# A change to a kernel

A Trainium2 kernel in raw Bass. Each change is traced through the code before it is run; then its result is given, and at the end why.

## The inputs

From the reference program:

~~~python
D_MODEL = 1024
BATCH = 1
SEQ = 256
DEPTH = 1
CHUNK = 64
N_META = 16
Q_BLOCK = 128
EPS = 1e-6
GLA_HEADS = 4
GLA_DK = 64
GLA_DV = 128
GLA_GATE_RANK = 16
GLA_TAU = 16.0
GLA_QK = GLA_HEADS * GLA_DK
GLA_VW = GLA_HEADS * GLA_DV
MLA_HEADS = 4
MLA_Q_RANK = 256
MLA_KV_RANK = 128
MLA_NOPE = 128
MLA_ROPE = 64
MLA_V = 128
MLA_OUT = MLA_HEADS * MLA_V
ROPE_BASE = 10000.0
D_MIX = GLA_VW + MLA_OUT
IN_WIDTHS = (GLA_QK, GLA_QK, GLA_VW, GLA_VW, GLA_GATE_RANK, MLA_Q_RANK, MLA_KV_RANK, MLA_ROPE)
D_IN = sum(IN_WIDTHS)
N_GROUPS = 8
EXPERTS_PER_GROUP = 8
N_EXPERTS = N_GROUPS * EXPERTS_PER_GROUP
TOP_K = 2
D_EXPERT = 512
MOE_BLOCK = 128
DEPTH_2 = 2
N_MEM = 256
N_MIXERS = 2
D_MIX_2 = D_MODEL
XA_HEADS = 4
XA_HEAD_DIM = D_MODEL // 16
D_XA = XA_HEADS * XA_HEAD_DIM
D_TOK = D_MIX_2 - D_XA
CONV_WIDTH = 3
ML_HEADS = 4
ML_HEAD_DIM = D_TOK // ML_HEADS
ML_CHUNK = 64
QK_CONV_WIDTH = 4
D_FF = 256 * int(math.ceil(8 * D_MODEL / 3 / 256))
LN_EPS = 1e-5
def setup_inputs(seed=0):
    out = dict(first_inputs(seed))
    for name, value in second_inputs(seed + 1).items():
        if name != "x":
            out[name + "_2"] = value
    return out
def setup_inputs(seed=0):
    import zlib
    import numpy as np
    out = dict(_drawn_inputs(seed))
    spreads = {}
    factors = {'gla_out_norm': 17.936,
     'mla_q_norm': 5.203,
     'mla_kv_norm': 6.314,
     'router_group_b': 33.719,
     'router_expert_b': 21.985,
     'head_norm_g_2': 29.938,
     'gla_b_a': 3.688,
     'ffn_norm': 7.242}
    for name, (base, spread) in spreads.items():
        noise = np.random.default_rng([zlib.crc32(name.encode()), seed]).standard_normal(out[name].shape)
        drawn = base * np.exp(spread * noise) if base else spread * noise
        out[name] = __import__('jax').numpy.asarray(drawn.astype(out[name].dtype))
    for name, factor in factors.items():
        out[name] = (out[name] * factor).astype(out[name].dtype)
    return out
~~~

## The kernel

This version passes the check below. Parts that the changes do not touch are left out, as marked.

~~~python
import numpy as np
from contextlib import ExitStack
import concourse.bass as bass
from concourse import mybir
F32 = mybir.dt.float32
I32 = mybir.dt.int32
ALU = mybir.AluOpType
ACT = mybir.ActivationFunctionType
AX = mybir.AxisListType
P = 128
D = 1024
KD = D // P
S = 256
TT = S // P
# ... lines 15 to 28 left out
NG, EG, NE, DE = 8, 8, 64, 512
# ... lines 30 to 38 left out
SLOTS = 8
XCHUNKS = 3 * NE
XH, XD = 4, 64
NM = 256
# ... lines 43 to 65 left out
def mid(ap, n):
    return ap.unsqueeze(2).broadcast_to([ap.shape[0], ap.shape[1], n])
def rep(ap, n):
    return ap.unsqueeze(1).broadcast_to([ap.shape[0], n, ap.shape[1]])
# ... lines 70 to 94 left out
class Front:
    def __init__(self, K, M, E, Y):
        self.K, self.M, self.E, self.Y, self.nc, self.ps, self.dram = K, M, E, Y, K.nc, K.ps, K.dram
# ... lines 98 to 106 left out
        K, M, Y, ld, dram = self.K, self.M, self.Y, self.ld, self.dram
# ... lines 108 to 158 left out
    def tensor(self, pe):
        K, M, Y, ps, ld = self.K, self.M, self.Y, self.ps, self.ld
# ... lines 161 to 167 left out
        for n in range(WARM):
            pe.matmul(ps[:, 7, 0:P], K.ident[:, :], K.ident[:, :], start=True, stop=True)
        for t in range(TT):
            pe.wait_ge(self.v_u, t + 1)
            for k in range(KD):
                i = pe.transpose(ps[:, 2 * t + k // 4, (k % 4) * P:(k % 4 + 1) * P], K.u[:, t, k * P:(k + 1) * P], K.ident[:, :])
# ... lines 174 to 176 left out
        for k in range(KD):
            i = pe.transpose(ps[:, 4, k * META:(k + 1) * META], M.uM[:, k * P:(k + 1) * P], K.ident[0:META, 0:META])
        i.then_inc(self.turned, 1)
        for n in range(WARM // 2):
            pe.matmul(ps[:, 7, 0:P], K.ident[:, :], K.ident[:, :], start=True, stop=True)
# ... lines 182 to 245 left out
        for t in range(TT):
            for pair in range(2):
                pe.transpose(ps[:, 3, t * S + pair * P:t * S + (pair + 1) * P], M.ke[:, pair, META + t * P:META + (t + 1) * P], K.ident[:, :])
        for pair in range(2):
            i = pe.transpose(ps[:, 0, pair * P:(pair + 1) * P], M.kem[:, pair, :, :].rearrange("p j t -> p (j t)"), K.ident[:, :])
# ... lines 251 to 258 left out
        for t in range(TT):
            pe.wait_ge(self.a_mla, A_MLA["qn"] if t == 0 else A_MLA["vv"])
            for k in range(KD):
                i = pe.transpose(ps[:, 4 + 2 * t + k // 4, (k % 4) * P:(k % 4 + 1) * P], Y.mem[:, t, k * P:(k + 1) * P], K.ident[:, :])
# ... lines 263 to 296 left out
        def keys(half):
            for k in range(4 * half, 4 * half + 4):
                i = pe.matmul(ps[:, 0, NM:2 * NM], Y.wkv0[:, k, 0:P], Y.memT[:, k, :], start=(k == 0), stop=(k == KD - 1))
# ... lines 300 to 315 left out
        for qt in range(TT):
            pe.wait_ge(self.v_mla, V_MLA["p0"] if qt == 0 else V_MLA["p1"])
            for hh in range(MH):
                for kt in range(qt + 1):
                    b = 6 if qt == 0 else 1 + kt
                    pe.transpose(ps[:, b, hh * P:(hh + 1) * P], M.sc[:, qt * MH + hh, META + kt * P:META + (kt + 1) * P], K.ident[:, :])
                i = pe.transpose(ps[0:META, 7 if qt == 0 else 4, hh * P:(hh + 1) * P], M.sc[:, qt * MH + hh, 0:META], K.ident[:, :])
# ... lines 323 to 346 left out
        def turn_rows(t):
            pe.wait_ge(self.v_route, V_ROUTE["h0"] + 2 * t)
            for k in range(KD):
                i = pe.transpose(ps[:, 4 + 2 * t + k // 4, (k % 4) * P:(k % 4 + 1) * P], K.h[:, t, k::KD], K.ident[:, :])
# ... lines 351 to 378 left out
    def late_memory(self, pe, q):
        Y, ps = self.Y, self.ps
        if q == 1:
            pe.wait_ge(self.ld["kv"], 80)
            for x, w in enumerate((Y.wk10, Y.wk11)):
                for k in range(KD):
                    i = pe.matmul(ps[:, 7, x * NM:(x + 1) * NM], w[:, k, :], Y.memT[:, k, :], start=(k == 0), stop=(k == KD - 1))
        elif q == 3:
            for k in range(KD):
                i = pe.matmul(ps[:, 7, 0:NM], Y.wk00[:, k, :], Y.memT[:, k, :], start=(k == 0), stop=(k == KD - 1))
# ... lines 389 to 395 left out
        K, M, ps = self.K, self.M, self.ps
        pe.wait_ge(self.v_route, V_ROUTE["cmp"])
        pe.matmul(ps[0:1, 7, 0:OVER_QUADS * QUAD], K.ones[0:NE, 0:1], M.cmp[:, :], start=True, stop=True).then_inc(self.route, 1)
    def scalar(self, a):
        K, M, Y, ps, ld, dram = self.K, self.M, self.Y, self.ps, self.ld, self.dram
# ... lines 401 to 513 left out
        for par in range(2):
            a.activation(K.memk[0:64, 2 + par, :], ps[64 * par:64 * (par + 1), 0, NM:2 * NM], ACT.Copy)
# ... lines 516 to 521 left out
    def late_memory_out(self, a, q):
        K, ps = self.K, self.ps
        a.wait_ge(self.mem, 5 + q)
        if q == 3:
            for par in range(2):
                i = a.activation(K.memk[0:64, par, :], ps[64 * par:64 * (par + 1), 7, 0:NM], ACT.Copy)
# ... lines 528 to 533 left out
    def vector(self, v):
        K, M, ps, ld = self.K, self.M, self.ps, self.ld
# ... lines 536 to 550 left out
        for t in range(TT):
            for b in range(2):
                v.wait_ge(self.turned, 2 * t + b + 1)
                v.tensor_tensor(M.uT[:, 4 * b:4 * b + 4, META + t * P:META + (t + 1) * P], natural(t, b),
                                mid(M.mixg[:, 4 * b:4 * b + 4], P), ALU.mult).then_inc(self.v_ut, 1)
        v.wait_ge(self.turned, 5)
        v.tensor_tensor(M.uT[:, :, 0:META], ps[:, 4, 0:KD * META].rearrange("p (k n) -> p k n", k=KD),
                        mid(M.mixg[:, :], META), ALU.mult).then_inc(self.v_ut, 1)
# ... lines 559 to 599 left out
        v.tensor_tensor(M.rtc[:, :, :], rq, rep(M.cos[:, META:L], 2), ALU.mult)
        for n in range(4):
            here, there = slice(HR * n, HR * (n + 1)), slice(HR * (n ^ 1), HR * (n ^ 1) + HR)
            i = v.tensor_tensor(M.rtq[here, :, :], rq[there, :, :], rep(M.sin[there, META:L], 2), ALU.mult)
# ... lines 604 to 610 left out
        for n in range(NCH):
            v.wait_ge(self.gla, GLA["u1"] if n < 2 else GLA["u3"])
            if n:
                c(v.tensor_tensor(M.st[:, n, :, :], M.st[:, n - 1, :, :], u(n), ALU.add))
                i = v.tensor_tensor(M.st[:, n, :, :], M.st[:, n, :, :], mid(M.dec[:, :, n], DV), ALU.mult)
            else:
                i = v.tensor_tensor(M.st[:, n, :, :], u(n), mid(M.dec[:, :, n], DV), ALU.mult)
# ... lines 618 to 647 left out
        for t in range(TT):
# ... lines 649 to 652 left out
            for b in range(2):
                i = v.tensor_tensor(M.rT[:, 4 * b:4 * b + 4, t * P:(t + 1) * P],
                                    ps[:, 4 + 2 * t + b, :].rearrange("p (k n) -> p k n", k=4),
                                    mid(M.fng[:, 4 * b:4 * b + 4], P), ALU.mult)
# ... lines 657 to 675 left out
        for t in range(TT):
            c(v.tensor_tensor(M.e64[:, t, :].rearrange("p (g e) -> p g e", g=NG), M.lg[:, t, NG:NG + NE].rearrange("p (g e) -> p g e", g=NG),
                              mid(M.gh[:, t, :], EG), ALU.mult))
# ... lines 679 to 685 left out
        for t in range(TT):
            for dst, one in ((M.x1, M.h1), (M.x2, M.h2)):
                i = v.tensor_tensor(dst[:, t, :].rearrange("p (g e) -> p g e", g=NG), mid(M.gh[:, t, :], EG), rep(one[:, t, :], NG), ALU.mult)
# ... lines 689 to 698 left out
        v.tensor_tensor(M.pos[:, :, :], rank, rep(M.e32[:, :], TT), ALU.add)
# ... lines 700 to 703 left out
        c(v.tensor_tensor(K.slotq[:, :, :], rep(M.first[:, :, :].rearrange("p n t -> p (n t)"), QUADS), mid(K.iotaq[:, :], 2 * TT),
                          ALU.subtract))
    def marked(self, v, pos, slot):
        K, M = self.K, self.M
# ... lines 708 to 715 left out
    def bounds(self, v):
        K, M, ps = self.K, self.M, self.ps
        c = lambda i: K.vc(v, i)
        c(v.tensor_tensor(M.gtm[:, :, :], mid(M.cnt[:, :], RANKS - 1), rep(M.i32[:, 1:RANKS], NE), ALU.is_gt))
# ... lines 720 to 724 left out
        c(v.scalar_tensor_tensor(out=M.e64[:, :, :], in0=M.hot[:, :, :], scalar=1.0 / FAR, in1=rep(M.nb[:, :], TT), op0=ALU.mult, op1=ALU.mult))
# ... lines 726 to 728 left out
        c(v.tensor_tensor(M.e64[0:NE, 0, :], M.ends[0:NE, :], K.ident[0:NE, 0:NE], ALU.mult))
# ... lines 730 to 732 left out
        K, M, ps = self.K, self.M, self.ps
        v.wait_ge(self.route, ROUTE["be"])
        v.tensor_scalar(K.table[:, 0:OVER_QUADS * QUAD], ps[0:1, 7, 0:OVER_QUADS * QUAD], float(NE - 1), None, ALU.min).then_inc(self.v_route, 1)
    def gpsimd(self, g):
        K, M = self.K, self.M
        K.pc(g, g.memset(K.ident[:, :], 0.0))
        g.affine_select(out=K.ident[:, :], in_=K.ident[:, :], compare_op=ALU.not_equal, fill=1.0, base=0, pattern=[[-1, P]],
# ... lines 740 to 754 left out
        K.pc(g, g.affine_select(out=K.earlier[:, :], in_=K.ones[:, :], compare_op=ALU.is_gt, fill=0.0, base=0, pattern=[[1, P]],
                                channel_multiplier=-1))
# ... lines 757 to 776 left out
        g.tensor_tensor(M.rg[:, :, :], M.rg[:, :, :], mid(M.gg[:, :], S), ALU.mult).then_inc(self.masked, 1)
# ... lines 778 to 786 left out
class Experts:
# ... lines 788 to 790 left out
        self.K, self.E, self.N, self.X, self.nc, self.ps = K, E, N, X, K.nc, K.ps
# ... lines 792 to 810 left out
        K, E = self.K, self.E
# ... lines 812 to 846 left out
    def tensor(self, pe):
        K, E, N, ps = self.K, self.E, self.N, self.ps
# ... lines 849 to 854 left out
        def turn_mix():
            for t in range(TT):
                i = pe.transpose(ps[:, 6, t * P:(t + 1) * P], E.mix[:, t, :], K.ident[:, :])
# ... lines 858 to 886 left out
        def combine_half(x, m):
            for t in range(TT):
                pe.matmul(ps[:, 6 - 2 * t + m, :], E.mixT[:, x, t, :], E.y[:, m * 512:(m + 1) * 512], start=True, stop=True)\
                  .then_inc(self.c_mm, 1)
        def turn_hid():
            for f in range(4):
                i = pe.transpose(ps[:, 0, f * P:(f + 1) * P], E.hid[:, f::4], K.ident[:, :])
            return i
        def combine(x, t):
            for c in range(2):
                i = pe.matmul(ps[:, 6 - 2 * t + c, :], E.mixT[:, x, t, :], E.y[:, c * 512:(c + 1) * 512], start=True, stop=True)
# ... lines 898 to 915 left out
        for q in range(QUADS):
# ... lines 917 to 927 left out
            if q == 4:
                pe.wait_ge(self.ld_ln, 80)
                pe.wait_ge(self.front.v_route, V_ROUTE["table"])
                pe.transpose(ps[:, 7, 0:104], N.lnr[:, :], K.ident[0:104, 0:104])
                pe.transpose(ps[:, 7, 104:170], N.cqr[:, :], K.ident[0:66, 0:66]).then_inc(self.ln_mm, 1)
# ... lines 933 to 979 left out
    def scalar(self, a):
        K, E, N, ps, dram = self.K, self.E, self.N, self.ps, self.K.dram
        def mix_copy(x):
            return a.activation(E.mixT[:, x, :, :], ps[:, 6, 0:TT * P].rearrange("p (t n) -> p t n", t=TT), ACT.Copy)
# ... lines 984 to 1028 left out
        K, E, N, ps = self.K, self.E, self.N, self.ps
# ... lines 1030 to 1041 left out
    def vector(self, v):
        K, E, N, ps = self.K, self.E, self.N, self.ps
# ... lines 1044 to 1052 left out
        def gathered(x, b):
            return v.tensor_tensor(E.xT[:, x, 4 * b:4 * b + 4, :], ps[:, 4 + b, :].rearrange("p (k n) -> p k n", k=4),
                                   mid(E.fng[:, 4 * b:4 * b + 4], P), ALU.mult)
# ... lines 1056 to 1145 left out
def whole(K, M, E, N, X, Y, out):
    nc, ps, sem, dram, h = K.nc, K.ps, K.sem, K.dram, K.h
# ... lines 1148 to 1151 left out
    xs = {n: sem("x_" + n) for n in ("qx", "xs_mm", "xmax", "xp", "xt_mm", "xt_out", "share", "xy_mm", "xy_out")}
# ... lines 1153 to 1165 left out
    GQ = 2 * HH + XH * XD
# ... lines 1167 to 1181 left out
    with nc.Block() as block:
# ... lines 1183 to 1220 left out
        def _(pe):
            def fill(bank, count):
                for n in range(count):
                    pe.matmul(ps[:, bank, 0:P], K.ident[:, :], K.ident[:, :], start=True, stop=True)
            def turn(j, t):
                for b in range(2):
                    pe.wait_ge(s["zn"], 4 * j + 2 * t + b + 1)
                    for k in range(4):
                        i = pe.transpose(ps[:, turned_at(j, t) + b, k * P:(k + 1) * P], h[:, t, (4 * b + k) * P:(4 * b + k + 1) * P],
                                         K.ident[:, :])
# ... lines 1231 to 1237 left out
            def ffn(n, j):
                at, t0, t1 = AT_FFN[n], slice(0, P), slice(P, S)
                def product(c, p):
                    bank, lo = GU[p]
                    bank += 4 if c % 2 == 0 else 0
                    for which in range(2):
                        i = at + 2 * c + which
                        w, m = w8(i), N.sums[:, sum_slot(n, 2 * c + which), :, :].rearrange("p j (k f) -> p j k f", k=4)
                        for k in range(4):
                            a, b = {1: (w[:, k, 0:P], N.xT[:, k, t0]), 2: (w[:, 4 + k, 0:P], N.xT[:, 4 + k, t0]),
                                    3: (m[:, 3, k, :], N.xT[:, 4 + k, t1]), 4: (w[:, 4 + k, P:FC], N.xs[:, 3, k, :]),
                                    5: (m[:, 0, k, :], N.xs[:, 0, k, :]), 6: (m[:, 1, k, :], N.xs[:, 1, k, :]),
                                    7: (m[:, 2, k, :], N.xs[:, 2, k, :])}[p]
# ... lines 1251 to 1264 left out
                def mixed(c):
                    pe.wait_ge(s["sum"], FPOS * n + 2 * c + 2)
                    for p in (3, 5, 7, 6, 4):
                        if c == 0 and p == 5:
                            pe.wait_ge(s["tx"], n + 1)
                        product(c, p)
                def down(c, p):
                    i, q = at + 2 * NFC + c, c % 4
                    w, m = w2(i), N.sums[:, sum_slot(n, 2 * NFC + c), :, :]
                    a, b = {1: (N.hT[:, c, 0, :], w[:, 0, 0:512]), 2: (N.hT[:, c, 2, :], w[:, 1, 0:512]),
                            3: (N.hs[:, q, 3, :], w[:, 1, 512:D]), 4: (N.hT[:, c, 3, :], m[:, 3, :]),
                            5: (N.hs[:, q, 0, :], m[:, 0, :]), 6: (N.hs[:, q, 1, :], m[:, 1, :]), 7: (N.hs[:, q, 2, :], m[:, 2, :])}[p]
                    mm = pe.matmul(ps[:, DB[p], :], a, b, start=(c == 0), stop=(c == NFC - 1))
                    if p == 4:
                        mm.then_inc(s["spent"], 1)
                    elif c == NFC - 1:
                        mm.then_inc(s["bank"], 1)
                def wait_down(c):
                    wait_chunk(pe, at + 2 * NFC + c)
                    pe.wait_ge(s["sum"], FPOS * n + 2 * NFC + c + 1)
                    pe.wait_ge(s["hsum"], NFC * n + c + 1)
                if n == 0:
                    fill(2, 6)
                    turn(j, 0)
                    fill(2, 5)
                first_tile(j)
                plain(0)
                turn(j, 1)
                plain(1)
                both_tiles(j)
                mixed(0)
                mixed(1)
                for c in range(2, NFC):
                    plain(c)
                    mixed(c)
                pe.wait_ge(s["post"], NFC * n + NFC - 1)
                for c in range(2):
                    wait_down(c)
                    for p in (1, 2, 6, 5):
                        down(c, p)
                pe.wait_ge(s["post"], NFC * n + NFC)
                for c in range(2):
                    for p in (3, 7, 4):
                        down(c, p)
                for c in range(2, NFC - TAIL):
                    wait_down(c)
                    for p in (1, 2, 6, 5, 3, 7, 4):
                        down(c, p)
                for c in range(NFC - TAIL, NFC):
                    wait_chunk(pe, at + 2 * NFC + c)
                for p in (1, 2, 6, 5, 3, 7, 4):
                    for c in range(NFC - TAIL, NFC):
                        if p == 6:
                            wait_down(c)
                        if p == 4 and c == NFC - 1 and n < 3:
                            turn(j + 1, 0)
                        down(c, p)
            def group(i, bank):
                wait_chunk(pe, i)
                for f2 in range(2):
                    for k in range(KD):
                        mm = pe.matmul(ps[:, bank, f2 * S:(f2 + 1) * S], w8(i)[:, k, f2 * P:(f2 + 1) * P], N.xT[:, k, :],
                                       start=(k == 0), stop=(k == KD - 1))
                mm.then_inc(s["spent"], 1)
            def tile_group(i, bank, t):
                if t == 0:
                    wait_chunk(pe, i)
                for f2 in range(2):
                    for k in range(KD):
                        mm = pe.matmul(ps[:, bank, f2 * S + t * P:f2 * S + (t + 1) * P], w8(i)[:, k, f2 * P:(f2 + 1) * P],
                                       N.xT[:, k, t * P:(t + 1) * P], start=(k == 0), stop=(k == KD - 1))
                return mm
            def scores(layer):
                pe.wait_ge(xs["qx"], 2 * (layer + 1))
                for n in range(TT * XH):
                    t, hh = divmod(n, XH)
                    mm = pe.matmul(ps[:, 4 + n // 2, (n % 2) * NM:(n % 2 + 1) * NM], X.qx[64 * layer:64 * (layer + 1), hh, t * P:(t + 1) * P],
                                   K.memk[64 * layer:64 * (layer + 1), hh, :], start=True, stop=True)
                mm.then_inc(xs["xs_mm"], 1)
            def turn_p(layer):
# ... lines 1345 to 1352 stand in the diff
                for m2 in range(2):
                    for m in range(2):
                        for par in range(2):
                            hh = 2 * m2 + par
                            mm = pe.matmul(ps[XD * par:XD * (par + 1), 4, m2 * S:(m2 + 1) * S], K.memv[:, layer, m, hh * XD:(hh + 1) * XD],
                                           X.xpT[:, hh::XH, m, :], start=(m == 0), stop=(m == 1))
                mm.then_inc(xs["xy_mm"], 1)
            def out_part(at, n, t, m):
                for k2 in range(2):
                    mm = pe.matmul(yb(t, m), X.mixT[:, 2 * OUT_K[n] + k2, t * P:(t + 1) * P], w2(at + n)[:, k2, m * 512:(m + 1) * 512],
                                   start=(n == 0 and k2 == 0), stop=(n == 3 and k2 == 1))
                if t == 1 and m == 1:
                    mm.then_inc(s["spent"], 1)
                elif n == 3:
                    mm.then_inc(s["bank"], 1)
            def out_memory(at, layer):
                wait_chunk(pe, at)
                pe.wait_ge(xs["xy_out"], layer + 1)
                for t in range(TT):
                    for m in range(2):
                        out_part(at, 0, t, m)
            def out_rest(at, tail, j):
                for t in range(TT):
                    for m in range(2):
                        if t == 1 and m == 1:
                            turn(j, 0)
                        for n in range(1, 4):
                            if t == 0 and m == 0:
                                wait_chunk(pe, at + n)
                            if m == 0:
                                tail(n, t)
                            out_part(at, n, t, m)
            def conv():
                at = AT_CONV
                first_tile(1)
                tile_group(at, 0, 0)
                turn(1, 1)
                tile_group(at + 1, 1, 0)
                both_tiles(1)
                tile_group(at, 0, 1).then_inc(s["spent"], 1)
                tile_group(at + 1, 1, 1).then_inc(s["spent"], 1)
                group(at + 2, 2)
                scores(0)
                group(at + 3, 3)
                group(at + 4, 0)
                turn_p(0)
                pe.wait_ge(cs["gate"], 1)
                group(at + 5, 1)
                pe.wait_ge(cs["pad"], 1)
                group(at + 6, 2)
                attend(0)
                pe.wait_ge(cs["gate"], 2)
                group(at + 7, 3)
                pe.wait_ge(cs["pad"], 2)
                group(at + 8, 0)
                pe.wait_ge(cs["gate"], 3)
                group(at + 9, 1)
                def tail(n, t):
                    if t == 0:
                        pe.wait_ge(cs["b"], n)
                out_memory(at + 10, 0)
                out_rest(at + 10, tail, 2)
            def lstm():
                at = AT_LSTM
                def gates(t):
                    for k in range(KD):
                        for f2 in range(2):
                            pe.matmul(ps[32 * f2:32 * f2 + HH, 0, t * P:(t + 1) * P], X.wgate[:, k, f2 * HH:(f2 + 1) * HH],
                                      N.xT[:, k, t * P:(t + 1) * P], start=(k == 0), stop=(k == KD - 1))
                pe.wait_ge(ls["gates"], 16)
                first_tile(4)
                gates(0)
                tile_group(at, 1, 0)
                turn(4, 1)
                tile_group(at + 1, 2, 0)
                both_tiles(4)
                gates(1)
                tile_group(at, 1, 1).then_inc(s["spent"], 1)
                tile_group(at + 1, 2, 1).then_inc(s["spent"], 1)
                group(at + 2, 3)
# ... lines 1433 to 1448 left out
                for t in range(TT):
                    pe.transpose(ps[:, 5, t * HH:(t + 1) * HH], X.ar[:, t * P:(t + 1) * P], K.ident[0:HH, 0:HH])
                    i = pe.transpose(ps[:, 5, 8 + t * HH:8 + (t + 1) * HH], X.em[:, t * P:(t + 1) * P], K.ident[0:HH, 0:HH])
# ... lines 1452 to 1466 left out
                PART = [(0, 1, 0), (2, 1, 64), (3, 4, 0), (5, 4, 64)]
                pe.wait_ge(ls["silu"], 10)
                pe.wait_ge(xs["xy_out"], 2)
                pe.wait_ge(ls["wt"], TT * HH)
                for st in range(TT):
                    for hh in range(HH):
                        o = ps[:, 4 + hh // 2, (hh % 2) * S:(hh % 2 + 1) * S] if st == 0 else ps[:, 6, hh * P:(hh + 1) * P]
                        A, B, lo = PART[hh]
                        pe.matmul(o, X.cv[:, 6 + A, st * P:(st + 1) * P], X.cv[:, A, st * P:S], start=True, stop=False)
# ... lines 1476 to 1495 left out
                for t in range(TT):
# ... lines 1497 to 1499 left out
                    for m in range(6):
                        i = pe.transpose(ps[:, 2 * t + m // 4, (m % 4) * P:(m % 4 + 1) * P], X.hh[:, t, m * P:(m + 1) * P], K.ident[:, :])
# ... lines 1502 to 1515 left out
        def _(a):
# ... lines 1517 to 1566 left out
            def exps(layer):
                a.wait_ge(xs["xmax"], layer + 1)
                for n in range(TT * XH):
                    a.activation(X.xp[:, n, :], ps[:, 4 + n // 2, (n % 2) * NM:(n % 2 + 1) * NM], ACT.Exp, bias=X.xmx[:, n:n + 1],
                                 scale=SC, accum_out=X.xsum[:, n:n + 1]).then_inc(xs["xp"], 1)
            def p_out(layer):
                a.wait_ge(xs["xt_mm"], layer + 1)
                a.activation(X.xpT[:, :, :, :].rearrange("p n m t -> p (n m t)"), ps[:, 4:8, :].rearrange("p b n -> p (b n)"),
                             ACT.Copy).then_inc(xs["xt_out"], 1)
# ... lines 1576 to 1627 left out
        def _(v):
# ... lines 1629 to 1759 left out
                    v.tensor_tensor(o[:, 2], b22, b12, ALU.subtract)
                    v.wait_ge(K.vc.sem, first)
                    c(v.tensor_tensor(o[:, 1], b22, o[:, 0], ALU.subtract))
                    v.tensor_tensor(o[:, 3], b21, o[:, 1], ALU.subtract).then_inc(s["sum"], 1)
            def token_sums(n, j):
                v.wait_ge(s["xt_v"], TT * (j + 1))
                v.wait_ge(s["xt_a"], TT * (j + 1))
                b11, b12, b21, b22 = N.xT[:, 0:4, 0:P], N.xT[:, 0:4, P:S], N.xT[:, 4:8, 0:P], N.xT[:, 4:8, P:S]
                first = K.vc.mark(v.tensor_tensor(N.xs[:, 0], b12, b11, ALU.subtract))
                v.tensor_tensor(N.xs[:, 2], b22, b12, ALU.subtract)
                v.wait_ge(K.vc.sem, first)
                c(v.tensor_tensor(N.xs[:, 1], b22, N.xs[:, 0], ALU.subtract))
                v.tensor_tensor(N.xs[:, 3], b21, N.xs[:, 1], ALU.subtract).then_inc(s["tx"], 1)
            def ffn(n, j):
                at = AT_FFN[n]
                def post(cc):
                    v.wait_ge(s["spent"], at + 2 * cc + 2)
                    if n or cc:
                        v.wait_ge(s["post"], NFC * n + cc)
                    if cc >= 2:
                        v.wait_ge(s["act"], NFC * n + cc - 1)
                        v.wait_ge(s["hid"], NFC * n + cc - 1)
                    base = 4 if cc % 2 == 0 else 0
                    prod = lambda p: ps[:, base + GU[p][0], GU[p][1]:GU[p][1] + 256].rearrange("p (w t) -> p w t", w=2)
                    u = lambda i: N.us[:, i, :, :]
                    o = lambda f2, t: N.cb[:, cc % 2, 2 * f2 + t, :, :]
                    v.wait_ge(s["kept"], (NFC + 1) * n + cc + 1)
                    one = N.p1[:, cc % 2, :, :]
                    u2 = K.vc.mark(v.tensor_tensor(u(0), one, prod(6), ALU.add))
                    v.tensor_tensor(o(0, 0), one, prod(2), ALU.add)
                    v.wait_ge(K.vc.sem, u2)
                    u3 = K.vc.mark(v.tensor_tensor(u(1), u(0), prod(7), ALU.add))
                    u4 = K.vc.mark(v.tensor_tensor(u(2), u(0), prod(5), ALU.add))
                    v.wait_ge(K.vc.sem, u3)
                    v.tensor_tensor(o(1, 1), u(1), prod(5), ALU.add)
                    v.wait_ge(K.vc.sem, u4)
                    v.tensor_tensor(o(0, 1), u(2), prod(3), ALU.add)
                    v.tensor_tensor(o(1, 0), u(1), prod(4), ALU.add).then_inc(s["post"], 1)
                def hidden(cc):
                    v.wait_ge(s["act"], NFC * n + cc + 1)
                    v.tensor_tensor(N.hT[:, cc, :, :], N.act[:, cc % 2, :, :], N.cb[:, cc % 2, :, 1, :], ALU.mult).then_inc(s["hid"], 1)
                def hidden_sums(cc):
                    v.wait_ge(s["hid"], NFC * n + cc + 1)
                    if cc >= 4:
                        v.wait_ge(s["spent"], at + 2 * NFC + cc - 3)
                    o, x = N.hs[:, cc % 4], N.hT[:, cc]
                    first = K.vc.mark(v.tensor_tensor(o[:, 0], x[:, 1], x[:, 3], ALU.add))
                    v.tensor_tensor(o[:, 2], x[:, 0], x[:, 1], ALU.subtract)
                    v.wait_ge(K.vc.sem, first)
                    c(v.tensor_tensor(o[:, 1], o[:, 0], x[:, 0], ALU.subtract))
                    v.tensor_tensor(o[:, 3], x[:, 2], o[:, 1], ALU.subtract).then_inc(s["hsum"], 1)
                token_sums(n, j)
                weight_sums(n, 2)
                weight_sums(n, 3)
                for cc in range(NFC):
                    post(cc)
                    weight_sums(n, 2 * cc + 4)
                    weight_sums(n, 2 * cc + 5)
                    hidden(cc)
                    if cc == 0:
                        rows(j)
                    if cc >= NFC - 2:
                        for m in range(2):
                            hidden_sums(2 * (cc - NFC + 2) + m)
                for cc in range(4, NFC):
                    weight_sums(n, 2 * NFC + cc)
                    hidden_sums(cc)
                if n == 1:
                    weight_sums(2, 0)
                    weight_sums(2, 1)
                merged(n, j + 1, 0.5 / ALPHA, at + FPOS)
            def queries(layer, bank, at):
                v.wait_ge(s["spent"], at + 1)
                src = ps[:, bank, :].rearrange("p (j t) -> p j t", j=2)
                for par in range(2):
                    v.tensor_copy(X.qx[64 * layer:64 * (layer + 1), par::2, :], src[64 * par:64 * (par + 1), :, :]).then_inc(xs["qx"], 1)
            def highest(layer):
                v.wait_ge(xs["xs_mm"], layer + 1)
                c(v.tensor_reduce(X.xmx[:, :], ps[:, 4:8, :].rearrange("p b (n m) -> p (b n) m", n=2), AX.X, ALU.max))
                v.tensor_scalar(X.xmx[:, :], X.xmx[:, :], -SC, None, ALU.mult).then_inc(xs["xmax"], 1)
# ... lines 1840 to 1846 stand in the diff
            def conv():
                at = AT_CONV
                rows(1)
                c(v.memset(X.pad[:, :, 0:QE], 0.0))
                queries(0, 0, at)
                def product(g):
                    v.wait_ge(cs["gate"], g + 1)
                    v.wait_ge(s["spent"], at + 2 * g + 3)
                    v.tensor_tensor(X.pad[:, 2 * g:2 * g + 2, E:E + S], X.cg[:, 2 * g:2 * g + 2, :],
                                    ps[:, (2 + 2 * g) % 4, :].rearrange("p (j t) -> p j t", j=2), ALU.mult).then_inc(cs["pad"], 1)
                    v.wait_ge(cs["pad"], g + 1)
                    for m in (2 * g, 2 * g + 1):
                        c(v.tensor_scalar(X.cv[:, m, :], X.pad[:, m, E:E + S], cw(m, E), None, ALU.mult))
                        for q in range(E):
                            c(v.scalar_tensor_tensor(out=X.cv[:, m, :], in0=X.pad[:, m, q:q + S], scalar=cw(m, q),
                                                     in1=X.cv[:, m, :], op0=ALU.mult, op1=ALU.add))
                def gated(g):
                    v.wait_ge(s["spent"], at + 8 + g)
                    v.tensor_tensor(X.mixT[:, 2 * g:2 * g + 2, :], X.cv[:, 2 * g:2 * g + 2, :],
                                    ps[:, (3 + g) % 4, :].rearrange("p (j t) -> p j t", j=2), ALU.mult).then_inc(cs["b"], 1)
                product(0)
                highest(0)
                shares(0)
                product(1)
                product(2)
                gated(0)
                turned_out(0)
                gated(1)
                gated(2)
                weight_sums(1, 0)
                weight_sums(1, 1)
                norm(2, 1.0 / ALPHA, at + 14)
            def lstm():
                at = AT_LSTM
                rows(4)
                queries(1, 1, at)
                v.memset(X.va[:, :, :, HD:HD + 1], 1.0)
                for hh in range(HH):
                    v.tensor_copy(X.rowsel[:, hh, :], K.ident[0:HH, hh:hh + 1].broadcast_to([HH, P]))
                v.wait_ge(s["ld_lstm"], 48)
                c(v.memset(X.pad[:, :, 0:QE], 0.0))
                c(v.tensor_scalar(X.ar[:, :], ps[0:HH, 0, 0:S], X.bg[0:HH, :], None, ALU.add))
                c(v.tensor_scalar(X.fx[:, :], ps[32:32 + HH, 0, 0:S], X.bg[32:32 + HH, :], None, ALU.add))
                v.scalar_tensor_tensor(out=X.fe[:, :], in0=X.fx[:, :], scalar=-1.0, in1=X.fx[:, :], op0=ALU.mult,
                                       op1=ALU.min).then_inc(ls["na"], 1)
                def padded(g):
                    v.wait_ge(s["spent"], at + 2 + g)
                    v.tensor_copy(X.pad[:, 2 * g:2 * g + 2, QE:QE + S], ps[:, (2 + g) % 4, :].rearrange("p (j t) -> p j t", j=2))\
                     .then_inc(ls["pad"], 1)
                    v.wait_ge(ls["pad"], g + 1)
                    for m in (2 * g, 2 * g + 1):
                        c(v.tensor_scalar(X.cv[:, m, :], X.pad[:, m, QE:QE + S], qw(m, QE), None, ALU.mult))
                        for q in range(QE):
                            i = v.scalar_tensor_tensor(out=X.cv[:, m, :], in0=X.pad[:, m, q:q + S], scalar=qw(m, q),
                                                       in1=X.cv[:, m, :], op0=ALU.mult, op1=ALU.add)
                            if m % 2 == 0 or q < QE - 1:
                                c(i)
                    i.then_inc(ls["conv"], 1)
                def values(n):
                    v.wait_ge(s["spent"], at + 8 + n)
                    for t in range(TT):
                        lo = n * FC
                        while lo < (n + 1) * FC:
                            hh, off = divmod(lo, HD)
                            m = min(HD - off, (n + 1) * FC - lo)
                            i = v.tensor_copy(X.va[:, t, hh, off:off + m], ps[:, n, t * FC + lo - n * FC:t * FC + lo - n * FC + m])
                            lo += m
                    i.then_inc(ls["va"], 1)
                padded(0)
                v.wait_ge(ls["lf"], 1)
                c(v.scalar_tensor_tensor(out=X.fx[:, :], in0=X.fx[:, :], scalar=0.0, in1=X.fe[:, :], op0=ALU.min, op1=ALU.subtract))
                c(v.tensor_tensor_scan(X.fe[:, :], K.ones4[:, :], X.fx[:, :], 0.0, ALU.mult, ALU.add))
                c(v.tensor_tensor(X.ar[:, :], X.ar[:, :], X.fe[:, :], ALU.subtract))
                v.tensor_tensor_scan(X.Mr[:, :], X.ar[:, :], X.ar[:, :], 0.0, ALU.max, ALU.max).then_inc(ls["row"], 1)
                v.wait_ge(ls["row"], 1)
                v.tensor_tensor(X.em[:, :], X.fe[:, :], X.Mr[:, :], ALU.add).then_inc(ls["em_in"], 1)
                highest(1)
                padded(1)
                shares(1)
                padded(2)
# ... lines 1927 to 1952 left out
                c(v.tensor_tensor(hv, num[:, :, 0:HD], mid(den, HD), ALU.mult))
# ... lines 1954 to 1967 left out
                for t in range(TT):
                    v.wait_ge(ls["y_mm"], t + 1)
                    v.tensor_copy(X.mixT[:, 0:4, t * P:(t + 1) * P], ps[:, 2 * t, :].rearrange("p (m t) -> p m t", m=4))
                    v.tensor_copy(X.mixT[:, 4:6, t * P:(t + 1) * P], ps[:, 2 * t + 1, 0:2 * P].rearrange("p (m t) -> p m t", m=2))\
# ... lines 1972 to 2006 left out
def place(nc, into, prefix, at, end, **shapes):
    for name, (shape, dt) in shapes.items():
        into.tiles[name] = nc.alloc_sbuf_tensor_at(prefix + name, list(shape), dt, offset=at)
        at += -(-int(np.prod(shape[1:])) * 4 // 32) * 32
        assert at <= end, (name, at - end)
    return at
def f(*shape):
    return (shape, F32)
def network(nc, dram, out):
    K = Kit()
    K.nc, K.dram = nc, dram
    with ExitStack() as ctx:
        K.sem = lambda name: ctx.enter_context(nc.semaphore(name))
        K.vc, K.ac, K.pc = Chain(K.sem("v_chain")), Chain(K.sem("a_chain")), Chain(K.sem("p_chain"))
        K.ps = ctx.enter_context(nc.psum_tensor("banks", [P, 8, 512], F32))
        base = -(-nc.sbuf_base // 32) * 32
        size = (nc.sbuf_usable_end - base) // 128 * 128
        ctx.enter_context(nc.sbuf_tensor("arena", [P, size // 4], F32))
        end = base + size
        c0 = place(nc, K, "c_", base, end, ident=f(P, P), ones=f(P, P), earlier=f(P, P), iota=f(P, P), iota_i=((P, P), I32), eps=f(P, 4),
                   iotaq=f(P, QUADS), h=f(P, TT, D), ones4=f(HH, S))
        c1 = place(nc, K, "c_", c0, end, memk=f(P, XH, NM))
        at = place(nc, K, "c_", c1, end, memv=f(P, 2, TT, XH * XD))
        N, E, M, X, Y = Kit(), Kit(), Kit(), Kit(), Kit()
        at = place(nc, N, "n_", at, end, lnT=f(P, 170), stats=f(P, TT, 2, 6), mv=f(P, TT, 2), root=f(P, TT), ss=f(P, 2, TT), warm=f(P, 1))
        at = place(nc, K, "k_", at, end, gate=f(P, 2, TT), slot=f(P, 2, TT), slotq=f(P, QUADS, 2 * TT),
                   table=((1, OVER_QUADS * QUAD + 1), I32))
        work = place(nc, E, "e_", at, end, fng=f(P, KD))
        A = end - SLOTS * 16384
        T = [A + n * 16384 for n in range(SLOTS)]
        place(nc, E, "e_", A, end, W=f(P, SLOTS, 4 * D))
        place(nc, X, "x_", A, T[4], ring=f(P, RING, KD * FC))
        low = place(nc, K, "k_", work, A, u=f(P, TT, D))
        E.arrived = [K.sem(f"e_arrived{n}") for n in range(SLOTS)]
        M.fng = E.fng
        place(nc, M, "p_", T[0], T[1], Wk=f(P, KD, GH * DK), Wq=f(P, KD, GH * DK))
        place(nc, M, "p_", T[1], T[2], Wa=f(P, KD, ROPE + RANK), Wlat=f(P, KD, QR + KVR))
        place(nc, M, "p_", T[2], T[3], Wv=f(P, KD, GH * DV))
        place(nc, M, "p_", T[3], T[4], Wr=f(P, KD, GH * DV))
        place(nc, K, "k_", T[4], T[6], wout=f(P, KD, D))
        place(nc, M, "p_", T[6], end, hM=f(META, D), uM=f(META, D), uT=f(P, KD, L), qT=f(P, 2, S), kT=f(P, 2, L), gx=f(P, 2, L), ge=f(P, 2, L),
              gl=f(P, 2, L), gb=f(P, 2, L), keep=f(P, 2, L))
        place(nc, M, "q_", T[0], T[1], kn=f(P, MH, L), qn=f(P, MH, S), vv=f(P, TT, MH * MV))
        place(nc, M, "q_", T[1], T[2], sc=f(P, TT * MH, L), ke_t=f(P, TT, 2, S), kem_t=f(P, S), vvM=f(META, MH * MV))
        place(nc, M, "q_", T[2], T[3], pTa=f(P, MH, S), pTb=f(P, MH, P), pTm=f(META, MH, S), att=f(P, TT, GH, P))
        place(nc, M, "q_", T[3], T[4], sq=f(P, GH, S), rinv=f(P, GH, S), yT=f(P, KD, S))
        place(nc, Y, "y_", T[6], T[7], wkv0=f(P, KD, 384))
        place(nc, Y, "y_", work, low, mem=f(P, TT, D))
        place(nc, M, "q_", work, low, st=f(P, NCH, 2, DV))
        place(nc, M, "p_", c0, c1, junk=f(P, D))
        place(nc, M, "p_", c1, c1 + 4096, sqkv=f(P, L), krS=f(ROPE, L), rt=f(ROPE, L))
        w0 = place(nc, M, "w_", low, A, v=f(P, TT, GH * DV), qz=f(P, 2, 2, S))
        w1 = place(nc, M, "w_", w0, A, wqn=f(P, 2, MH, NOPE))
        w2 = place(nc, M, "w_", w1, A, vM=f(P, GH * DV), kem=f(P, 2, 4, 2 * META))
        w3 = place(nc, M, "w_", w2, A, wqr=f(P, 2, MH, ROPE), wqs=f(P, 2, MH, ROPE), wkvb=f(P, 1024), cos=f(P, L), sin=f(P, L), qlT=f(P, 2, S),
                   kvT=f(P, L))
        k0 = low + 35 * 1024 + 512
        place(nc, M, "w_", k0 - 2624, k0, wr=f(P, KD, NG + NE), br=f(P, NG + NE))
        place(nc, M, "p_", w3, k0 - 2624, sqql=f(P, 2, S), alT=f(RANK, L))
        w4 = place(nc, M, "w_", k0, A, ke=f(P, 2, L), krz=f(ROPE + 1, 2, L))
        w5 = place(nc, M, "w_", w4, A, wa2=f(RANK, GH * DK), inv128=f(P, P), inv256=f(P, P),
                   mixg=f(P, KD), ba=f(P, 2), gg=f(P, GH), qg=f(P, 2), kvg=f(P, 1), ss=f(P, TT), rs=f(P, TT), ssM=f(META, 1), rsM=f(META, 1),
                   dec=f(P, 2, NCH + 1), mx=f(P, TT * MH), rsum=f(P, TT * MH), warm=f(P, 1))
        place(nc, Y, "y_", w5, A, memT=f(P, KD, NM))
        place(nc, Y, "y_", w5 - 20480, w5, wk00=f(P, KD, P), wk10=f(P, KD, P), wk11=f(P, KD, P), wv1=f(P, KD, 256))
        place(nc, M, "q_", low, w0, rT=f(P, KD, S))
        place(nc, M, "q_", w0, w1, rg=f(P, GH, S))
        place(nc, M, "p_", k0, w4, rk=f(P, L), rq=f(P, S))
        place(nc, M, "q_", k0, w4, junk2=f(P, D))
        place(nc, M, "p_", w5, A, rtq=f(P, 2, S), rtc=f(P, 2, S))
        place(nc, M, "q_", w2, w3, qr=f(ROPE + 1, MH, S))
        n0 = place(nc, E, "e_", low, A, one=f(P, 4, TT, P), pick=f(P, TT, P), mix=f(P, TT, P), mixT=f(P, 2, TT, P))
        n1 = place(nc, E, "e_", n0, A, act=f(P, DE), hid=f(P, DE), xT=f(P, 2, KD, P), hT=f(P, 4, P))
        place(nc, E, "e_", n0, n1, y=f(P, D))
        late = w5 - 12288
        place(nc, M, "r_", n0, n0 + 2048, lg=f(P, TT, NG + NE), t0=f(P, TT), t1=f(P, TT), ge8=f(P, TT, NG), tmp8=f(P, TT, EG), gh=f(P, TT, NG),
              gp=f(P, TT), sel=f(P, TT, EG), m1=f(P, TT), m2=f(P, TT), h1=f(P, TT, EG), h2=f(P, TT, EG), ee=f(P, TT))
        place(nc, M, "r_", n0 + 2048, n0 + 4096, cnt=f(P, NE), nb=f(P, NE), ends=f(P, NE), first=f(P, 2, TT))
        place(nc, M, "r_", n0 + 8192, late - 8192, e64=f(P, TT, NE), x1=f(P, TT, NE), x2=f(P, TT, NE), hot=f(P, TT, NE),
              gtm=f(P, NE, RANKS - 1), i8=f(P, TT, EG), i8i=((P, TT, EG), I32), i32=f(P, RANKS), i32i=((P, RANKS), I32), e32i=((P, NE), I32),
              ecol=f(NE, 1), cmp=f(NE, OVER_QUADS * QUAD), pos=f(P, TT, NE), e32=f(P, NE), off=f(P, NE))
        place(nc, N, "n_", w5 - 12288, w5, lnr=f(104, P), cqr=f(66, P))
# ... lines 2089 to 2095 stand in the diff
        place(nc, X, "x_", n1, A - 4096, act=f(P, 2, 4, P), cb=f(P, 2, 4, 2, P), us=f(P, 3, 2, P), xs=f(P, 4, 4, P), p1=f(P, 2, 2, P))
        place(nc, X, "x_", xe, A - 4096, hs=f(P, 4, 4, P))
        place(nc, X, "x_", n1 + 4096, A - 4096, ud=f(P, 3, 512), pd=f(P, 512))
        place(nc, X, "x_", T[4], end, sums=f(P, SUMS, 4, 512), hT=f(P, NFC, 4, P))
        place(nc, X, "x_", T[4], end, xp=f(P, TT * XH, NM), xpT=f(P, TT * XH, 2, P), pad=f(P, 12, S + QW - 1), cv=f(P, 12, S),
              qkh=f(64, 4, S), rowsel=f(HH, HH, P), wt=f(P, TT, HH, S), va=f(P, TT, HH, HD + 1))
        N.xT, N.b, N.act, N.hT, N.cb, N.us, N.xs, N.ud, N.sums, N.hs, N.p1, N.pd = X.xT, X.b, X.act, X.hT, X.cb, X.us, X.xs, X.ud, X.sums, X.hs, X.p1, X.pd
        X.hh = X.pad[:, :, :].rearrange("p i t -> p (i t)")[:, 0:TT * TOK].rearrange("p (t n) -> p t n", t=TT)
        X.cg = X.wt[:, :, :, :].rearrange("p a b t -> p (a b) t")[:, 0:6, :]
        N.junk = E.one[:, :, :, :].rearrange("p n t k -> p (n t k)")
        whole(K, M, E, N, X, Y, out)
_INS = ['x', 'meta_tokens', 'mix_norm', 'w_in', 'gla_w_a2', 'gla_b_a', 'gla_out_norm', 'mla_q_norm', 'mla_w_qb',
        'mla_kv_norm', 'mla_w_kvb', 'w_out', 'ffn_norm', 'router_group_w', 'router_group_b', 'router_expert_w',
        'router_expert_b', 'expert_w_gate', 'expert_w_up', 'expert_w_down', 'final_norm', 'mem_2', 'ln_g_2', 'ln_b_2',
        'ffn_w_gate_2', 'ffn_w_up_2', 'ffn_w_down_2', 'w_kv_mem_2', 'w_out_2', 'w_in_conv_2', 'conv_w_2', 'w_in_mlstm_2',
        'b_gates_2', 'qk_conv_w_2', 'head_norm_g_2']
def rotary_tables():
    pos = np.concatenate([META + np.arange(S), np.arange(META)]).astype(np.float32)
    inv = (10000.0 ** (-np.arange(0, ROPE, 2) / ROPE)).astype(np.float32)
    ang = (inv[:, None] * pos[None, :]).astype(np.float32).astype(np.float64)
    c, s = np.cos(ang).astype(np.float32), np.sin(ang).astype(np.float32)
    return np.concatenate([c, c]), np.concatenate([s, -s])
def kernel(**inputs):
    import concourse.bacc as bacc
    from concourse.bass_utils import run_bass_kernel_spmd
    nc = bacc.Bacc("TRN2", target_bir_lowering=False, num_devices=1)
    arrays = {name: np.ascontiguousarray(inputs[name]) for name in _INS}
    arrays["rope_cos"], arrays["rope_sin"] = rotary_tables()
    dram = {name: nc.dram_tensor("in_" + name, a.shape, mybir.dt.from_np(a.dtype), kind="ExternalInput").ap()
            for name, a in arrays.items()}
    out = nc.dram_tensor("out_x", (S, D), F32, kind="ExternalOutput").ap()
    network(nc, dram, out)
    r = run_bass_kernel_spmd(nc, [{"in_" + name: a for name, a in arrays.items()}], core_ids=[0])
    return r.results[0]["out_x"].reshape(1, S, D)
~~~

## The check

Each version is built for the chip and then run in the instruction-level simulator with its race detector on. The run must end, and the outputs must be finite and agree with the reference within bounds. A version can fail by a data race, a semaphore race, a deadlock, NaN or inf, wrong values, a read of memory that it has not written, or a refusal by the build. The simulator fills memory that was never written with NaN and refuses most reads of bytes that still belong to an earlier tile. The race detector takes semaphore waits and drains, with what follows from them, as order. Queue order serves between TensorE's matmuls and transposes, except in the row-tile case below; on another engine it does not order a compute instruction's write after an earlier compute instruction's read, whatever the distance. It also counts as data races, when nothing orders them, two engines on one PSUM bank and 32-partition quadrant, reads included; two matmuls from different row tiles of one tiling mode into one bank and quadrant; and two Pool instructions in which different Q7 cores both read or both write the same 16 partitions, the cores being counted from each operand's start partition. A wait on an engine's compute instruction covers its earlier compute instructions. Most reads of SBUF or PSUM bytes last written under another tensor's name are refused, padding included.

## Change 1, to the kernel above

~~~diff
--- before.py
+++ after.py
@@ -1345,8 +1345,8 @@
                 pe.wait_ge(xs["share"], layer + 1)
                 for n in range(TT * XH):
                     for m in range(2):
-                        i = pe.matmul(ps[:, 4 + n // 2, ((n % 2) * 2 + m) * P:((n % 2) * 2 + m + 1) * P],
-                                      X.xp[:, n, m * P:(m + 1) * P], X.share[:, n, :], start=True, stop=True)
+                        i = pe.transpose(ps[:, 4 + n // 2, ((n % 2) * 2 + m) * P:((n % 2) * 2 + m + 1) * P],
+                                         X.xp[:, n, m * P:(m + 1) * P], K.ident[:, :])
                 i.then_inc(xs["xt_mm"], 1)
             def attend(layer):
                 pe.wait_ge(xs["xt_out"], layer + 1)
@@ -1840,7 +1840,7 @@
             def shares(layer):
                 v.wait_ge(xs["xp"], TT * XH * (layer + 1))
                 c(v.reciprocal(X.xsum[:, :], X.xsum[:, :]))
-                v.tensor_tensor(X.share[:, :, :], rep(K.ident[:, :], TT * XH), mid(X.xsum[:, :], P), ALU.mult).then_inc(xs["share"], 1)
+                v.tensor_tensor(X.xp[:, :, :], X.xp[:, :, :], mid(X.xsum[:, :], NM), ALU.mult).then_inc(xs["share"], 1)
             def turned_out(layer):
                 v.wait_ge(xs["xy_mm"], layer + 1)
                 v.tensor_copy(X.mixT[:, 6:8, :], ps[:, 4, :].rearrange("p (m t) -> p m t", m=2)).then_inc(xs["xy_out"], 1)
@@ -2089,7 +2089,7 @@
         place(nc, N, "n_", A - 4096, A, g=f(P, D))
         n1 = place(nc, X, "x_", low, A, b=f(P, D))
         place(nc, X, "x_", work, low, xT=f(P, KD, S))
-        xe = place(nc, X, "x_", n1, A - 4096, mixT=f(P, KD, S), qx=f(P, XH, S), share=f(P, TT * XH, P),
+        xe = place(nc, X, "x_", n1, A - 4096, mixT=f(P, KD, S), qx=f(P, XH, S), space=f(P, TT * XH, P),
               og=f(P, TT, TOK), room=f(P, 6, P), xmx=f(P, TT * XH), xsum=f(P, TT * XH), wgate=f(P, KD, 2 * HH), bg=f(32 + HH, 1), hg=f(P, TOK))
         place(nc, X, "x_", xe, A - 4096, fx=f(HH, S), fe=f(HH, S),
               ar=f(HH, S), Mr=f(HH, S), em=f(HH, S), col=f(P, 16), den=f(P, TT * HH, 1), hst=f(P, 8, 6), hmv=f(P, 8, 2), hrs=f(P, 8))
~~~

### Trace

1. Hunks in order. `turn_p`: sixteen matmuls of `X.xp` against `X.share` become `pe.transpose` with `K.ident`; banks 4 to 7 and semaphore `xt_mm` are kept. `shares`: the product into `X.share` becomes an in-place product on `X.xp`, [128, 8, 256], with `mid(X.xsum[:, :], NM)`; it still increments `share`. `place`: `share=f(P, TT * XH, P)` is renamed `space`, same shape, same place.

2. Is the arithmetic the same? Before, out[m, t] = sum over s of xp[s, n, m] * ident[s, t] / xsum[s, n], which is xp[t, n, m] / xsum[t, n]. After, VectorE forms xp[t, n, m] / xsum[t, n] and TensorE turns it as `in.T @ identity`. The values agree up to rounding. `c(v.reciprocal(...))` still makes the reciprocal first.

3. Do the shapes fit? `mid` unsqueezes [128, 8] to [128, 8, 1] and broadcasts to [128, 8, 256]; `xp=f(P, TT * XH, NM)` is [128, 8, 256]. Both inputs and the output are fp32 in SBUF. All operands start at partition 0, so the cross-quadrant hang condition is not met. The in-place output has the same pattern as input 0, element on element.

4. Transposes by hand. n=0, m=0 writes bank 4 columns 0:128 from xp[:, 0, 0:128]. n=3, m=1 writes bank 5, block (1*2+1)=3, columns 384:512, from xp[:, 3, 128:256]. n=7, m=1 writes bank 7 columns 384:512. Each input is [128, 128], as is the identity, and the fp32 output matches the input dtype, which the Trainium skill's PSUM page requires of a transpose. `p_out` flattens banks 4:8 to index 4*(n//2)+2*(n%2)+m = 2n+m, which is `xpT`'s layout [n, m, t]. Nothing moves for `attend`.

5. Could clearing of written bits hurt? Each block is written once and never accumulated, and clearing touches bits rather than data. `attend` writes bank 4 later with `start=(m == 0)` after waiting on `xt_out`, so it does not depend on the bits left here.

6. Is the new VectorE access to xp ordered after ScalarE's writes? `exps` increments `xp` once per activation, eight per layer; `shares` waits for 8 in layer 0 and 16 in layer 1. All eight writes and their `accum_out` columns are complete then. The same wait precedes the reciprocal.

7. Is TensorE ordered after the new write? The product carries `then_inc(xs["share"], 1)` and `turn_p` waits for layer+1, first 1 and then 2. That wait also covers the exps' reads of banks 4 to 7, because VectorE had waited for them before incrementing. The transposes' bank writes therefore have no overlapping reader.

8. Does the next layer overwrite xp too soon? `exps(1)` waits for `xmax` 2, incremented by VectorE in `highest(1)`. That in turn waits for `xs_mm` 2, which TensorE increments after `turn_p(0)` in its order. VectorE's earlier write is covered by the wait on its later instruction, and TensorE's reads by `xs_mm`.

9. xp lies at T[4], where `N.sums` also starts. Could `weight_sums(1, 0)` race the new VectorE read or write of xp, given that queue order does not order write after read on VectorE? Between them in `conv` stands `turned_out(0)`, which waits for `xy_mm` 1. TensorE increments that after `turn_p(0)`, which had waited for `share` 1. The in-place product is finished by that chain. In `lstm` the late lines are left out, but any overwrite there already had to follow TensorE's reads of xp, and those reads follow `share` 2. Neighbours `pad`, `cv`, `xpT` and `va` have separate offsets in the same `place` call, so `product(1)` and `padded(2)` touch other bytes.

10. Are bytes read under the right name? xp is wholly written by the eight activations as `x_xp`, 256 columns each, before the product reads it, and rewritten under that name. `space` is never read in the printed code. No printed line still uses `X.share`; the omitted lines cannot be checked. Offsets of `og`, `room` and all after stay fixed, so space does not change.

11. Cycles: the waits and increments are the same in number and position. VectorE needs xp from ScalarE, ScalarE needs `xmax` from VectorE issued earlier, and TensorE needs `share`. No new edge points backwards.

12. Weighing: no fault found. The riskiest access is the in-place write of xp, shared between three engines and aliased by `sums`; `pe.wait_ge(xs["share"], layer + 1)` closes it towards TensorE and `v.wait_ge(xs["xy_mm"], layer + 1)` towards the later overwrite. A hidden use of `X.share` is the remaining doubt. The forecast is a pass.

Verdict before the run: it passes the check (chance of passing: 94 in 100).

### Result

The version passed the check.

## Why change 1 passed

A near version read memory that it had not written, or went out of bounds:

~~~text
RuntimeError: Attempt to read data for sbuf tensor x_xs_227 (id: 185) accessed memory that's potentially conflicting with
  - x_bg_212 (line 2009, 
~~~

From that version to this one:

~~~diff
--- before.py
+++ after.py
@@ -2090,5 +2090,5 @@
         n1 = place(nc, X, "x_", low, A, b=f(P, D))
         place(nc, X, "x_", work, low, xT=f(P, KD, S))
-        xe = place(nc, X, "x_", n1, A - 4096, mixT=f(P, KD, S), qx=f(P, XH, S),
+        xe = place(nc, X, "x_", n1, A - 4096, mixT=f(P, KD, S), qx=f(P, XH, S), space=f(P, TT * XH, P),
               og=f(P, TT, TOK), room=f(P, 6, P), xmx=f(P, TT * XH), xsum=f(P, TT * XH), wgate=f(P, KD, 2 * HH), bg=f(32 + HH, 1), hg=f(P, TOK))
         place(nc, X, "x_", xe, A - 4096, fx=f(HH, S), fe=f(HH, S),
~~~

The easiest place to break was the arena layout, not the softmax. Within a partition, `share` takes 8 * 128 * 4 = 4096 bytes, and this version keeps them as `space=f(P, TT * XH, P)`.

With it, counted from `n1`, `mixT` ends at 8192, `qx` at 12288, `space` at 16384, `og` at 22528 and `room` at 25600. The overlapping placement `act, cb, us, xs, p1` ends at exactly 25600, with `xs` at 15360 to 23552. So `xmx` starts exactly at that end, and `xsum`, `wgate`, `bg` and `hg` lie past it.

The near version lacks `space`. Everything after `qx` drops by 4096: `xmx` starts at 21504, `wgate` at 21568 and `bg` at 21824, inside `xs`. The message names that pair: a read of `x_xs` met bytes belonging to `x_bg`. The read is likely in an ffn product; the lines that load `bg` are left out. The rule comes from the check: most reads of SBUF or PSUM bytes last written under another tensor's name are refused.

The new data path also holds. `shares` waits for all eight `xp` increments, and `turn_p` waits on `share` before transposing. Before `sums` reuses the bytes of `xp`, `turned_out(0)` waits on `xy_mm`.

The trace in hindsight. The forecast was right. Steps 6, 7 and 9 close the in-place write with real waits. Step 10 closes the layout with "Offsets of `og`, `room` and all after stay fixed", though it drew only a space conclusion and did not see that those offsets keep `bg` out of `xs`. Step 9 rested on left-out lines for the late `lstm` overwrites, and step 10 could not check hidden uses of `X.share`; the build and the simulator run settle both for the checker. A chip run is not run.

To carry over. When a change retires a buffer in a sequential `place` call, add up the offsets of every later name and compare them with the other placements over the same base. A dead name may be the spacer that keeps long-lived tensors clear.
